# A change to a kernel

A Trainium2 kernel in Tile. Each change is traced through the code before it is run; then its result is given, and at the end why.

## The inputs

From the reference program:

~~~python
D_MODEL = 1024
BATCH = 1
SEQ = 256
DEPTH = 2
HEAD_DIM = 64
EPS = 1e-6
S5_WIDTH = 256
S5_GROUP = 16
S5_GROUPS = S5_WIDTH // S5_GROUP
S5_STATE = 64
CONV_WIDTH = D_MODEL - S5_WIDTH
CONV_HEADS = CONV_WIDTH // HEAD_DIM
CONV_K = 3
IN_EVEN = S5_WIDTH + 3 * CONV_WIDTH
MOBA_HEADS = 4
NSA_HEADS = 12
NSA_KV_HEADS = 2
NSA_GROUP = NSA_HEADS // NSA_KV_HEADS
MOBA_W = MOBA_HEADS * HEAD_DIM
NSA_W = NSA_HEADS * HEAD_DIM
KV_W = NSA_KV_HEADS * HEAD_DIM
IN_ODD = 3 * MOBA_W + NSA_W + 6 * KV_W + 3 * NSA_HEADS
MOBA_BLOCK = 256
MOBA_TOPK = 3
CMP_BLOCK = 32
CMP_STRIDE = 16
CMP_HIDDEN = 256
SEL_BLOCK = 64
SEL_TOPK = 8
WINDOW = 512
Q_BLOCK = 64
FORCED_SCORE = 1e4
N_GROUPS = 4
EXPERTS_PER_GROUP = 4
N_EXPERTS = N_GROUPS * EXPERTS_PER_GROUP
EXPERT_TOPK = 2
EXPERT_FF = 256
kernel_name = 'hybrid_s5_conv_moba_nsa_hmoe'
~~~

The reference program's inputs, by name, type and shape:

~~~text
x: float32 [1, 256, 1024]
ev_norm_mix: float32 [1, 1024]
ev_w_in: float32 [1, 1024, 2560]
ev_w_out: float32 [1, 1024, 1024]
s5_lam_re: float32 [1, 16, 64]
s5_lam_im: float32 [1, 16, 64]
s5_log_dt: float32 [1, 16]
s5_b_re: float32 [1, 16, 64, 16]
s5_b_im: float32 [1, 16, 64, 16]
s5_c_re: float32 [1, 16, 16, 64]
s5_c_im: float32 [1, 16, 16, 64]
s5_d: float32 [1, 256]
s5_w_glu: float32 [1, 256, 256]
conv_w: float32 [1, 3, 768]
conv_b: float32 [1, 768]
od_norm_mix: float32 [1, 1024]
od_w_in: float32 [1, 1024, 2340]
od_w_out: float32 [1, 1024, 1024]
moba_q_norm: float32 [1, 64]
moba_k_norm: float32 [1, 64]
nsa_q_norm: float32 [1, 64]
nsa_kcmp_norm: float32 [1, 64]
nsa_ksel_norm: float32 [1, 64]
nsa_kwin_norm: float32 [1, 64]
cmp_pe_k: float32 [1, 32, 64]
cmp_w1_k: float32 [1, 2048, 256]
cmp_w2_k: float32 [1, 256, 64]
cmp_pe_v: float32 [1, 32, 64]
cmp_w1_v: float32 [1, 2048, 256]
cmp_w2_v: float32 [1, 256, 64]
moe_norm: float32 [2, 1024]
moe_w_group: float32 [2, 1024, 4]
moe_b_group: float32 [2, 4]
moe_w_expert: float32 [2, 1024, 16]
moe_b_expert: float32 [2, 16]
moe_w_gate: float32 [2, 16, 1024, 256]
moe_w_up: float32 [2, 16, 1024, 256]
moe_w_down: float32 [2, 16, 256, 1024]
~~~

## The kernel

This version passes the check below. Parts that the changes do not touch are left out, as marked.

~~~python
import math
from contextlib import ExitStack
import concourse.bass as bass
import concourse.tile as tile
from concourse import mybir
from concourse._compat import with_exitstack
F32 = mybir.dt.float32
F32R = mybir.dt.float32r
BF = mybir.dt.bfloat16
I32 = mybir.dt.int32
AF = mybir.ActivationFunctionType
OP = mybir.AluOpType
AX = mybir.AxisListType
EPS = 1e-6
RND = 12582912.0
LOG2E = 1.4426950408889634
LN2H, LN2L = 0.693359375, -2.12194440e-4
EXPC = (1 / 720, 1 / 120, 1 / 24, 1 / 6, 0.5, 1.0, 1.0)
NEG = -1e30
P = 128
_CST = {}
_SML = {}
_S5 = {}
def _table(d, items):
    o = 0
    for n, w in items:
        d[n] = (o, w)
        o += w
    return o
NCST = _table(_CST, [("tri", 128), ("iota", 64), ("cmask", 128), ("m01", 32), ("blk", 128), ("rep", 192), ("bm", 6),
                     ("least", 16), ("sel", 20)])
NSM0 = 8 * 3 + 12 + 32 + 128
NSML = _table(_SML, [("ldt", 8), ("lr", 8), ("li", 8), ("trig", 12), ("gcol", 32), ("ident", 128),
                     ("d", 2), ("cw", 18), ("cb", 6), ("gain", 6),
                     ("rb", 40), ("wr", 320), ("pe", 32), ("w2", 256)])
NS5 = _table(_S5, [("b", 256), ("c", 256), ("glu", 512)])
EV_SPLIT = 'vvvvvvvvvvvvvvvvvvvv'
EV_STEPS = '0000000001111111111221111000'
EV_CONV = 'vvvvvv'
OD_SPLIT = 'vvvvvvvvvvvvvvppvvpppvvppppppppppppp'
OD_ORDER = 'T0 S3 C1 M3 E2 Q V-1 D'
EV_OUT_POOL = ()
OD_OUT_POOL = (1, 3, 5, 9, 11, 13)
OD_WAIT = {1: 3, 3: 3, 4: 2, 5: 3, 6: 1, 7: 3}
FIX = 6
OD_SLABS = [(0, 512), (512, 292), (804, 512), (1316, 512), (1828, 512)]
@with_exitstack
def tile_trunk(ctx: ExitStack, tc: tile.TileContext, x, cst, sml, s5c, ev_w_in, ev_w_out, od_w_in, od_w_out,
               cw1k, cw1v, w_gate, w_up, w_down, out):
    nc = tc.nc
    pe, ve, ac, po, sy = nc.tensor, nc.vector, nc.scalar, nc.gpsimd, nc.sync
    cpool = ctx.enter_context(tc.tile_pool(name="consts", bufs=1))
    ring = ctx.enter_context(tc.tile_pool(name="ring", bufs=10))
    big = ctx.enter_context(tc.tile_pool(name="big", bufs=1))
    psum = ctx.enter_context(tc.tile_pool(name="psum", bufs=2, space=bass.MemoryType.PSUM))
    def ps(tag, shape, dt=F32):
        return psum.tile(shape, dt, name=tag, tag=tag, bufs={"acc": 3, "mm": 2, "tp": 2, "o": 1}[tag])
    ctx.enter_context(tc.manual_schedule())
    h = big.tile([P, 2, 1024], F32, name="h")
    S = cpool.tile([P, NSML], F32, name="sml")
    C = cpool.tile([P, NCST], F32, name="cst")
    sy.dma_start(S[:, :NSM0], sml[:, :NSM0])
    def load_x(f):
        v = slice(f * 512, (f + 1) * 512)
        sy.dma_start(h[:, :, v], x[:, v].rearrange("(t p) n -> p t n", p=P))
    load_x(0)
    def cs(n):
        o, w = _CST[n]
        return C[:, o:o + w]
    def sm(n):
        o, w = _SML[n]
        return S[:, o:o + w]
    ident = sm("ident")
    zero = cpool.tile([P, P], BF, name="zero")
    ve.memset(zero, 0.0)
    spare = cpool.tile([P, 1], F32, name="spare")
    ve.memset(spare, 1.0)
    gcol = sm("gcol").rearrange("p (i c) -> p i c", i=4)
    def slab():
        return ring.tile([P, 2048], F32, name="slab")
    def load_ev(i, parts=1):
        out = []
        for k in range(2):
            s = slab().rearrange("p (i n) -> p i n", i=2)
            n = 2 // parts
            for m in range(parts):
                o = 4 * i + 2 * k + m * n
                sy.dma_start(s[:, m * n:(m + 1) * n], ev_w_in[o:o + n].rearrange("i p n -> p i n"))
                if o == 0:
                    load_x(1)
            out += [s[:, m].rearrange("p (c n) -> p c n", c=8) for m in range(2)]
        return out
    def load_od(i):
        off, n = OD_SLABS[i]
        out = []
        for k in range(2):
            s = slab()[:, :4 * n]
            sy.dma_start(s, bass.AP(tensor=od_w_in.tensor, offset=od_w_in.offset + off * 1024 + k * 4 * n,
                                    ap=[[8 * n, P], [1, 4 * n]]))
            out.append(s.rearrange("p (c n) -> p c n", c=4))
        return out
    def load_out(src):
        out = []
        for k in range(4):
            s = slab().rearrange("p (c n) -> p c n", c=2)
            sy.dma_start(s, src[k * 2 * P:(k + 1) * 2 * P, :].rearrange("(c p) n -> p c n", p=P))
            out += [s[:, 0], s[:, 1]]
        return out
    def expert(w, l, e):
        return w[l, e] if isinstance(e, int) else w[l, bass.ds(e, 1)].rearrange("o a b -> (o a) b")
    def load_expert(l, e, s=None):
        return [load_half(l, e, m, slab() if s is None else s[m]) for m in range(2)]
    def load_half(l, e, m, s):
        v = s.rearrange("p (k c n) -> p k c n", k=2, c=4)
        for k, w in enumerate((w_gate, w_up)):
            sy.dma_start(v[:, k], expert(w, l, e).rearrange("(p c) f -> p c f", c=8)[:, 4 * m:4 * m + 4])
        return v
    def load_down(l, es):
        out = []
        for e in es:
            s = slab().rearrange("p (c n) -> p c n", c=2)
            sy.dma_start(s, expert(w_down, l, e).rearrange("(p c) d -> p c d", c=2))
            out.append(s)
        return out
    MAGIC = float(0x5F3759DF)
    half = [slice(0, 64), slice(64, 128)]
    def rsq2(pool, y, v, shape, eng=None):
        e = eng or ve
        t = [pool.tile(list(shape), F32, name=f"rsq{i}_{len(shape)}_{shape[-1]}", bufs=2) for i in range(2)]
# ... lines 130 to 139 left out
    def sumsq(ss, t):
        junk = big.tile([P, 1024], BF, name="junk")
        ac.activation(junk, h[:, t], AF.Square, accum_out=ss[:, t:t + 1])
    def rstd(ss, eng=None):
        rs = big.tile([P, 2], F32, name="rs", bufs=2)
        (eng or ve).tensor_scalar(ss, ss, 1.0 / 1024, EPS, op0=OP.mult, op1=OP.add)
        rsq2(big, rs, ss, (P, 2), eng)
        return rs
    def root_rstd(ss, rs):
        e = [big.tile([P, 2], F32, name=f"rt{i}", bufs=2) for i in range(2)]
        ve.scalar_tensor_tensor(ss[:, 0], ss[:, 1], 1.0 / 1024, ss[:, 0], op0=OP.mult, op1=OP.add)
        ac.activation(e[0], ss[:, 0], AF.Sqrt)
        yield
        ve.reciprocal(rs, e[0])
        ve.tensor_tensor(e[1], rs, rs, op=OP.mult)
        ve.scalar_tensor_tensor(e[1], e[1], -0.5, ss[:, 0], op0=OP.mult, op1=OP.mult)
        ve.scalar_tensor_tensor(rs, e[1], 1.5, rs, op0=OP.add, op1=OP.mult)
    def new_ss():
        return big.tile([P, 2], F32, name="ss", bufs=2)
    def split(hi, lo, src, eng=None):
        ac.activation(hi, src, AF.Copy)
        (eng or ve).tensor_tensor(lo, src, hi.bitcast(F32), op=OP.subtract)
    def copy(i, o, s):
        if i % 2:
            ac.activation(o, s, AF.Copy)
        else:
            ve.tensor_copy(o, s)
    def col(v, c):
        return v[:, c * P:(c + 1) * P]
    def h_T(i):
        xh = big.tile([P, 8, 256], F32R, name="xh")
        xl = big.tile([P, 8, 256], F32R, name="xl")
        def steps():
            for c0 in range(0, 8, 2):
                p = ps("acc", [P, 2, 2, P])
                for c in range(2):
                    for t in range(2):
                        pe.transpose(p[:, c, t], col(h[:, t], c0 + c), ident)
                for lo in range(2):
                    for c in range(2):
                        g = gcol[:, i, c0 + c:c0 + c + 1]
                        w = p[:, c].rearrange("p t n -> p (t n)")
                        if lo:
                            ve.scalar_tensor_tensor(xl[:, c0 + c], w, g, xh[:, c0 + c].bitcast(F32), op0=OP.mult,
                                                    op1=OP.subtract)
                        else:
                            ac.activation(xh[:, c0 + c], w, AF.Copy, scale=g)
                yield c0
        return xh, xl, steps()
    def warm(n):
        p = ps("tp", [P, 512])
        for _ in range(n):
            pe.matmul(p.rearrange("p (a n) -> p a n", a=4), zero, zero[:, None, :].to_broadcast([P, 4, P]), start=True,
                      stop=True)
    def late_consts():
        nonlocal identb, trib, cmaskb, onesb, wr
        identb = cpool.tile([P, P], BF, name="identb")
        po.tensor_copy(identb, ident)
        trib = cpool.tile([P, P], BF, name="trib")
        po.tensor_copy(trib, cs("tri"))
        cmaskb = cpool.tile([P, P], BF, name="cmaskb")
        po.tensor_copy(cmaskb, cs("cmask"))
        onesb = cpool.tile([P, P], BF, name="onesb")
        po.memset(onesb, 1.0)
# ... lines 204 to 209 left out
    def even():
        with tc.tile_pool(name="even", bufs=1, reuse_waits="tile") as sp:
            order = [("u", 0), ("u", 1)] + [(k, j) for j in range(6) for k in ("xc", "gc", "gb")]
            W, slabs = {}, {}
            def weights(i):
                if i < 20:
                    wh = sp.tile([P, 8, P], F32R, name="w", bufs=6)
                    wl = sp.tile([P, 8, P], F32R, name="w", bufs=6)
                    W[i] = [wh, wl]
                    if i:
                        parts(i, 0, 8)
            def parts(i, a, b):
                wh, wl = W[i][:2]
                split(wh[:, a:b], wl[:, a:b], slabs[i // 4][i % 4][:, a:b], po if EV_SPLIT[i] == 'p' else ve)
            s5 = S5(sp)
            s5.first()
            slabs[0] = load_ev(0, 2)
            s5.load()
            s5.tail = s5.prep()
            next(s5.tail)
            slabs[1] = load_ev(1)
            sy.dma_start(S[:, NSM0:], sml[:, NSM0:])
# ... lines 232 to 238 left out
            def mm(i, c0, c1):
                if c0 == 0:
                    W[i].append(ps("mm" if i > 1 else "acc", [P, 256]))
                wh, wl, p = W[i]
                for n, (a, b) in enumerate(((wh, xh), (wh, xl), (wl, xh))):
                    for c in range(c0, c1):
                        pe.matmul(p, a[:, c], b[:, c], start=(c == 0 and n == 0), stop=(c == 7 and n == 2))
                return p
# ... lines 247 to 258 left out
            sumsq(ss, 1)
            rs = rstd(ss)
            rB = sp.tile([P, 2, 256], F32, name="rB")
            yh = big.tile([P, 8, 256], F32R, name="yh")
            yl = big.tile([P, 8, 256], F32R, name="yl")
            uT = sp.tile([P, 2, 256], F32, name="uT")
            z = sp.tile([P, 258], F32, name="z")
            ve.memset(z[:, 0:2], 0.0)
            st = {}
            tt = ve.tensor_tensor
            steps = s5.steps(yh, yl)
            at = {i: int(EV_STEPS[i]) for i in range(20)}
            dense = None
            for i, (k, j) in enumerate(order):
# ... lines 273 to 275 left out
                if k == "u":
                    st[j] = p
                    if j:
                        pr = ps("tp", [P, 256])
                        for t in range(2):
                            pe.transpose(pr[:, t * P:(t + 1) * P], rs[:, t:t + 1].to_broadcast([P, P]), ident)
                        ac.activation(rB[:, 0], pr, AF.Copy)
                        ac.activation(rB[:, 1], pr, AF.Square)
                        for t in range(2):
                            tt(uT[:, t], st[t], rB[:, 0], op=OP.mult)
                        s5.shuffle(uT)
                        slabs[4] = load_ev(4)
                        wo = load_out(ev_w_out)
                elif k == "xc":
                    st["xc"] = sp.tile([P, 256], F32, name="xc")
                    tt(st["xc"], p, rB[:, 1], op=OP.mult)
                elif k == "gc":
                    tt(z[:, 2:], p, st["xc"], op=OP.mult)
                    cv = sp.tile([P, 256], F32, name="cv")
                    cw, cb = sm("cw").rearrange("p (k j) -> p k j", k=3), sm("cb")
                    ac.activation(cv, z[:, 0:256], AF.Identity, scale=cw[:, 0, j:j + 1], bias=cb[:, j:j + 1])
                    ve.scalar_tensor_tensor(cv, z[:, 1:257], cw[:, 1, j:j + 1], cv, op0=OP.mult, op1=OP.add)
                    ve.scalar_tensor_tensor(cv, z[:, 2:258], cw[:, 2, j:j + 1], cv, op0=OP.mult, op1=OP.add)
                    (po if EV_CONV[j] == 'p' else ve).tensor_tensor(cv, cv, rB[:, 0], op=OP.mult)
                    st["cv"] = cv
                else:
                    y = sp.tile([P, 256], F32, name="yb", tag="xc")
                    tt(y, p, st["cv"], op=OP.mult)
                    split(yh[:, 2 + j], yl[:, 2 + j], y)
                if i == 17:
                    dense = Dense(lambda: sp.tile([P, 1024], F32R, name="w", bufs=6), 1024,
                                  [((2 + i) % 8, wo[i], 0) for i in range(8)], yh, yl, EV_OUT_POOL)
                if i > 17:
                    dense.weights(2)
                for _ in range(at.get(i, 0)):
                    next(steps)
            go = lambda n: [next(steps) for _ in range(n)]
            bank = {(t, f): ps("o" if t * f else "acc", [P, 512]) for t in range(2) for f in range(2)}
            hooks = {i: (lambda i=i: go(int(EV_STEPS[20 + i]))) for i in range(8)}
            dense.run(0, 8, bank, 2, hooks, 2, 2, router_in)
    class Dense:
        def __init__(s, alloc, n, units, yh, yl, pool):
            s.alloc, s.n, s.units, s.yh, s.yl, s.pool, s.W, s.done = alloc, n, units, yh, yl, pool, {}, 0
        def weights(s, k):
            while s.done < min(k, len(s.units)):
                _, v, o = s.units[s.done]
                wh, wl = s.alloc(), s.alloc()
                ac.activation(wh, v[:, o:o + s.n], AF.Copy)
                (po if s.done in s.pool else ve).tensor_tensor(wl, v[:, o:o + s.n], wh.bitcast(F32), op=OP.subtract)
                s.W[s.done] = wh, wl
                s.done += 1
        def mm(s, i, t, acc, first, last, fs=None):
            c = s.units[i][0]
            wh, wl = s.W[i]
            for m, (a, b) in enumerate(((s.yh, wh), (s.yl, wh), (s.yh, wl))):
                for f in fs or range(s.n // 512):
                    pe.matmul(acc[t, f], a[:, c, t * P:(t + 1) * P], b[:, f * 512:(f + 1) * 512],
                              start=(first and m == 0), stop=(last and m == 2))
        def run(s, i0, i1, acc, ahead, hooks, tail, n_last, last):
            for i in range(i0, i1 - tail):
                s.weights(i + ahead)
                if i in hooks:
                    hooks[i]()
                for t in range(2):
                    s.mm(i, t, acc, i == i0, i == i1 - 1)
            s.weights(i1)
            ac.activation(spare, spare, AF.Sqrt)
            fs = range(s.n // 512)
            for t, bank in [(0, fs)] + [(1, [f]) for f in fs]:
                for i in range(i1 - tail, i1):
                    if t and bank[0] == fs[-1] and i == i1 - n_last:
                        last()
                    s.mm(i, t, acc, i == i0, i == i1 - 1, bank)
                for f in bank:
                    s.add(t, f, acc)
        def add(s, t, f, acc):
            o = s.units[-1][2] if s.n == 512 else f * 512
            v = h[:, t, o:o + 512]
            ve.tensor_tensor(v, v, acc[t, f], op=OP.add)
            if not t or o < 512:
                half_sum(t, o // 512)
            if not t and o:
                x_in["xh"] = big.tile([P, 2, 8, P], F32R, name="xhm", tag="xh")
                first_part(0)
    class S5:
        def __init__(s, sp):
            s.sp = sp
        def first(s):
            sp = s.sp
            s.T = T = lambda n, shape=(P, 8), dt=F32: sp.tile(list(shape), dt, name=n)
# ... lines 366 to 379 left out
                ve.memset(s.rc[:, i, 1:2], c1)
            ve.memset(s.one[:, 0:1], -1.0)
            ve.memset(s.one[:, 1:2], 0.0)
            s.Bk = T("s5Bk", (P, 8, 4, 32))
            s.Z = [T(f"s5Z{i}", (P, 2, 8, 32)) for i in range(2)]
            s.mt = T("s5mt", (P, 8, 64))
            s.Cb = T("s5Cb", (P, 2, 8, 32))
            po.memset(s.Cb, 0.0)
            po.memset(s.Bk, 0.0)
            for v in s.Z:
                po.memset(v, 0.0)
            po.memset(s.mt, 0.0)
            s.dt = T("s5dt")
            r, n, bits, o = T("s5r0"), T("s5n0"), T("s5b0", dt=I32), s.dt
            ts, stt = ve.tensor_scalar, ve.scalar_tensor_tensor
            ve.tensor_copy(s.co[:, 2:, 1:3], sm("trig").rearrange("p (k i) -> p k i", i=2))
            ts(r, sm("ldt"), -150.0, 150.0, op0=OP.max, op1=OP.min)
            ts(n, r, LOG2E, RND, op0=OP.mult, op1=OP.add)
            ts(n, n, -RND, None, op0=OP.add)
# ... lines 399 to 410 left out
            ve.tensor_tensor(s.den, s.den, t3, op=OP.add)
            ve.reciprocal(s.den, s.den)
        def load(s):
            s.cw = s.sp.tile([P, NS5], F32, name="s5c")
            sy.dma_start(s.cw, s5c)
            s.glu = s.cw[:, _S5["glu"][0]:][:, :_S5["glu"][1]]
        def prep(s):
            T = s.T
            v2 = lambda n: s.cw[:, _S5[n][0]:_S5[n][0] + _S5[n][1]].rearrange("p (r a h) -> p r a h", r=2, a=8)
            ts, tt = po.tensor_scalar, po.tensor_tensor
            lr, li, den = sm("lr"), sm("li"), s.den
            o = _SML["lr"][0]
            lam = S[:, o:o + 16].rearrange("p (i a) -> p i a", i=2)
            b2 = lambda v: v[:, None, :].to_broadcast([P, 2, 8])
            rc = lambda i: s.rc[:, i, :, None].to_broadcast([P, 2, 8])
            co = lambda k: s.co[:, k, :, None].to_broadcast([P, 3, 8])
            W = T("s5W", (P, 4, 8))
            v, th, n, q = W[:, 0:4:3], W[:, 3], T("s5n", (P, 2, 8)), T("s5q", (P, 2, 8))
# ... lines 429 to 433 left out
            for i in range(1, 5):
                tt(q, n, rc(i), op=OP.mult)
                tt(v, v, q, op=OP.subtract)
            tt(W[:, 1:3], b2(th), b2(th), op=OP.mult)
            f = T("s5p", (P, 3, 8))
# ... lines 439 to 453 left out
            ts(ab, m, 0.0, 2.0, op0=OP.max, op1=OP.mult)
            tt(ab, ab, m, op=OP.subtract)
            ts(cq, ab, -1.0, 1.0, op0=OP.mult, op1=OP.add)
            ts(sq, ab, -1.0, 2.0, op0=OP.mult, op1=OP.add)
# ... lines 458 to 461 left out
            tt(y2, f[:, 1:3], b2(sq), op=OP.mult)
            tt(U[:, 0], y1[:, 1], y2[:, 0], op=OP.subtract)
            tt(U[:, 1], y1[:, 0], y2[:, 1], op=OP.add)
            s.A = A = T("s5A", (P, 4, 2, 8))
# ... lines 466 to 470 left out
            tt(fz[:, 0], y1[:, 0], y2[:, 1], op=OP.add)
            tt(fz[:, 1], y1[:, 1], y2[:, 0], op=OP.subtract)
            tt(fz, fz, b2(den), op=OP.mult)
            def cmul(o, a, b):
                tt(y1, a, b2(b[:, 0]), op=OP.mult)
                tt(y2, a, b2(b[:, 1]), op=OP.mult)
                tt(o[:, 0], y1[:, 0], y2[:, 1], op=OP.subtract)
                tt(o[:, 1], y1[:, 1], y2[:, 0], op=OP.add)
            cmul(A[:, 1], A[:, 0], A[:, 0])
            b4 = lambda v: v[:, None, None, :].to_broadcast([P, 2, 2, 8])
            tt(x1, A[:, 0:2], b4(A[:, 1, 0]), op=OP.mult)
            tt(x2, A[:, 0:2], b4(A[:, 1, 1]), op=OP.mult)
            tt(A[:, 2:4, 0], x1[:, :, 0], x2[:, :, 1], op=OP.subtract)
            tt(A[:, 2:4, 1], x1[:, :, 1], x2[:, :, 0], op=OP.add)
            s.cc = v2("c")
            s.nci = T("s5nci", (P, 8, 16))
            ts(s.nci, s.cc[:, 1], -1.0, None, op0=OP.mult)
            w12 = s.sp.tile([P, 2, 4, 8, 16], F32, name="s5w", tag="s5X")
            w1, w2 = w12[:, 0], w12[:, 1]
            s.Bc = Bc = T("s5Bc", (P, 4, 2, 8, 16))
            b, bf = v2("b"), lambda c: c[:, None, :, None].to_broadcast([P, 2, 8, 16])
            tt(w1[:, 0:2], b, bf(fz[:, 0]), op=OP.mult)
            tt(w2[:, 0:2], b, bf(fz[:, 1]), op=OP.mult)
            tt(Bc[:, 0, 0], w1[:, 0], w2[:, 1], op=OP.subtract)
            tt(Bc[:, 0, 1], w1[:, 1], w2[:, 0], op=OP.add)
            ak = lambda n, r: A[:, 0:n, r, :, None].to_broadcast([P, n, 8, 16])
            vk = lambda n, v: v[:, None].to_broadcast([P, n, 8, 16])
            for r in range(2):
                tt(w1[:, 0:3], vk(3, Bc[:, 0, r]), ak(3, 0), op=OP.mult)
                tt(w2[:, 0:3], vk(3, Bc[:, 0, 1 - r]), ak(3, 1), op=OP.mult)
                tt(Bc[:, 1:4, r], w1[:, 0:3], w2[:, 0:3], op=OP.add if r else OP.subtract)
            E = T("s5E", (P, 2, 8, 64))
            U2 = T("s5U2", (P, 2, 8))
            cmul(U2, U, U)
            cmul(E[:, :, :, 0], U2, U2)
            e1, e2 = w1.rearrange("p k a h -> p (k a h)"), w2.rearrange("p k a h -> p (k a h)")
            n = 1
            while n < 64:
                g = min(n, 32)
                for j in range(0, n, g):
# ... lines 511 to 513 left out
                    tt(f2, E[:, :, :, j:j + g], last[1], op=OP.mult)
                    tt(E[:, 0, :, n + j:n + j + g], f1[:, 0], f2[:, 1], op=OP.subtract)
                    tt(E[:, 1, :, n + j:n + j + g], f1[:, 1], f2[:, 0], op=OP.add)
                n *= 2
# ... lines 518 to 527 left out
            tt(m2, mag, mag, op=OP.mult)
            tt(m2, m2, m2, op=OP.mult)
            po.tensor_copy(s.mt[:, :, 1:], m2[:, :, None].to_broadcast([P, 8, 63]))
            yield
            s.Oc = Oc = s.sp.tile([P, 4, 2, 8, 16], F32, name="s5Oc", tag="s5Bc")
            for r, (i, j) in enumerate(((s.cc[:, 0], s.nci), (s.nci, s.cc[:, 0]))):
                tt(w1, vk(4, i), ak(4, 0), op=OP.mult)
                tt(w2, vk(4, j), ak(4, 1), op=OP.mult)
                tt(Oc[:, :, r], w1, w2, op=OP.subtract if r else OP.add)
        def shuffle(s, uT):
            sp = s.sp
            s.uT = uT
            uS = sp.tile([P, 2, 4, 64], F32, name="uS")
            ve.tensor_copy(uS, uT.rearrange("p i (c s) -> p i s c", s=4))
            s.u4 = u4 = sp.tile([P, 9, 64], F32, name="u4")
            ve.memset(u4[:, 8], 0.0)
            for k in range(4):
                for m in range(4):
                    sy.dma_start(u4[32 * k:32 * k + 32, m:8:4], uS[32 * m:32 * m + 32, :, 3 - k])
        def spread(s, v, i):
            Z = s.Z[i % 2]
            for q in range(2):
                sl, o = slice(64 * q, 64 * q + 64), slice(16 * q, 16 * q + 16)
                copy(1, Z[sl, :, :, o].rearrange("p r a h -> p (r a) h"), v[sl].rearrange("p r a h -> p (r a) h"))
            return Z
        def steps(s, yh, yl):
# ... lines 554 to 556 left out
            def rows(r):
                for q in range(2):
                    sl, o = slice(64 * q, 64 * q + 64), slice(16 * q, 16 * q + 16)
                    copy(q, s.Bk[sl, :, :, o], s.Bc[sl, :, r].rearrange("p k a h -> p a k h"))
            rows(0)
            for q in range(2):
                sl, o = slice(64 * q, 64 * q + 64), slice(16 * q, 16 * q + 16)
                copy(1, Cb[sl, 0, :, o], s.cc[sl, 0])
                copy(1, Cb[sl, 1, :, o], s.nci[sl])
            yield
            s.ET = T("s5ET", (P, 2, 8, P))
            for r in range(2):
                for a0 in (0, 4):
                    p = ps("tp", [P, 4, P])
                    for a in range(4):
                        pe.transpose(p[:, a], s.Bk[:, a0 + a].rearrange("p k h -> p (k h)"), ident)
                    ac.activation(s.ET[:, r, a0:a0 + 4], p, AF.Copy)
                if r == 0:
                    rows(1)
# ... lines 576 to 580 left out
                    pe.matmul(banks[r][a // 4][:, a % 4], s.ET[:, r, a], u4[:, a * 64:a * 64 + P], start=True, stop=True)
            D = sp.tile([P, 2, 8, 64], F32, name="s5D", tag="s5Bk")
            t12 = sp.tile([P, 2, 2, 8, 64], F32, name="s5t", tag="s5ET")
            for r in range(2):
                for i in range(2):
                    ac.activation(D[:, r, 4 * i:4 * i + 4], banks[r][i][:, :, 0:64], AF.Copy)
            s.K = T("s5K", (P, 2, 4, P))
            Z = [s.spread(s.Bc[:, l], l) for l in range(2)]
            yield
            pk = [ps("tp", [P, 4, P]) for _ in range(2)]
            def lag(l):
                for i in range(2):
                    f = lambda v: v[:, 4 * i:4 * i + 4].rearrange("p a h -> p (a h)")
                    pe.matmul(pk[i][:, l], f(Z[l][:, 0]), f(Cb[:, 0]), start=True, stop=False)
                    pe.matmul(pk[i][:, l], f(Z[l][:, 1]), f(Cb[:, 1]), start=False, stop=True)
            for l in range(2):
                lag(l)
            Z += [s.spread(s.Bc[:, l], l) for l in (2, 3)]
            yield
            for l in (2, 3):
                lag(l)
            for i in range(2):
                tt(s.K[:, i], pk[i], cs("blk")[:, None, :].to_broadcast([P, 4, P]), op=OP.mult)
                ve.scalar_tensor_tensor(s.K[:, i, 0], ident, sm("d")[:, i:i + 1], s.K[:, i, 0],
                                        op0=OP.mult, op1=OP.add)
            next(s.tail, None)
            yield
            turn = lambda o, v, r: tt(o, v, s.E[:, r:r + 1].to_broadcast([P, 2, 8, 64]), op=OP.mult)
            turn(t12[:, 0], D, 0)
            yield
            turn(t12[:, 1], D, 1)
            yield
            tt(D[:, 0], t12[:, 0, 0], t12[:, 1, 1], op=OP.add)
            tt(D[:, 1], t12[:, 0, 1], t12[:, 1, 0], op=OP.subtract)
            yield
            flat = lambda v: v.rearrange("p a c -> p (a c)")
            for r in range(2):
                ve.tensor_tensor_scan(flat(t12[:, 0, r]), flat(s.mt), flat(D[:, r]), 0.0, op0=OP.mult, op1=OP.add)
                yield
            X = T("s5X", (P, 2, 8, 65))
# ... lines 621 to 624 left out
            yield
            tt(X[:, 0, :, 1:], D[:, 0], t12[:, 1, 1], op=OP.subtract)
            tt(X[:, 1, :, 1:], D[:, 1], t12[:, 1, 0], op=OP.add)
            yield
            Z = [s.spread(s.Oc[:, t], t) for t in range(2)]
            yield
            u = s.uT.rearrange("p i (c s) -> p i s c", s=4)
            p = [ps("tp", [P, 4, 64]) for _ in range(2)]
            def out(t):
                for i in range(2):
                    for r in range(2):
                        for m in range(4):
                            sl = slice(32 * m, 32 * m + 32)
                            pe.matmul(p[i][sl, t], Z[t][:, r, 4 * i + m], X[:, r, 4 * i + m, 0:64],
                                      start=False, stop=True, skip_group_check=True, tile_position=(0, 32 * m))
            for i in range(2):
# ... lines 641 to 643 left out
            for t in range(2):
                out(t)
            Z += [s.spread(s.Oc[:, t], t) for t in (2, 3)]
            yield
            for t in (2, 3):
                out(t)
            yT = sp.tile([P, 2, 256], F32, name="s5yT", tag="uS")
# ... lines 651 to 654 left out
            for m in range(2):
                p = ps("tp", [P, 256])
                for k in range(2):
                    pe.matmul(p, glu[:, k, m * P:(m + 1) * P], yT[:, k], start=(k == 0), stop=(k == 1))
                sg = sp.tile([P, 256], F32, name="s5g", tag=f"s5Z{m}")
                ac.activation(sg, p, AF.Sigmoid)
                tt(sg, sg, yT[:, m], op=OP.mult)
                split(yh[:, m], yl[:, m], sg)
            yield
    def odd():
        with tc.tile_pool(name="odd", bufs=1, reuse_waits="tile") as sp:
            T = lambda n, shape, dt=F32, bufs=1, tag=None: sp.tile(list(shape), dt, name=n, bufs=bufs, tag=tag or n)
            tt, ts, tr, stt = ve.tensor_tensor, ve.tensor_scalar, ve.tensor_reduce, ve.scalar_tensor_tensor
            gk_m, gkc, gks, gkw = [sm("gain")[:, i:i + 1] for i in (1, 3, 4, 5)]
            slabs = {0: load_od(0), 2: load_od(2)}
            w1 = []
            for src in (cw1k, cw1v):
                w1.append([])
                for k in range(2):
                    s = slab().rearrange("p (j n) -> p j n", j=8)
                    sy.dma_start(s, src[k * 1024:(k + 1) * 1024, :].rearrange("(j p) n -> p j n", p=P))
                    w1[-1].append(s)
            slabs[1] = load_od(1)
            jobs = []
            def work():
                for j in list(jobs):
                    if next(j, jobs) is jobs:
                        jobs.remove(j)
            pieces = [(0, 0, 256), (0, 256, 256), (1, 0, 292), (2, 0, 256), (2, 256, 256), (3, 0, 256), (3, 256, 256),
                      (4, 0, 256), (4, 256, 256)]
            order = (0, 1, 3, 2, 4, 5, 7, 6, 8)
            W, acc, after = {}, {}, {}
            wtile = lambda: T("w", (P, 584), F32R, 7)
            nq = 0
            def prep(q):
                if q < 36:
                    s, o, n = pieces[order[q // 4]]
                    if s not in slabs:
                        slabs[s] = load_od(s)
                    v = slabs[s][q % 4 // 2][:, 2 * (q % 2):2 * (q % 2) + 2, o:o + n]
                    w = [wtile()[:, :2 * n].rearrange("p (c n) -> p c n", c=2) for _ in range(2)]
                    split(w[0], w[1], v, po if OD_SPLIT[q] == 'p' else ve)
                    W[q] = w
# ... lines 698 to 706 left out
                            acc[i] = [ps("acc", [P, 512])[:, :n] for _ in range(2)]
# ... lines 708 to 720 left out
            def quanta(n):
                for _ in range(n):
                    quantum()
            fl = big.tile([P, 2, 16, 64], F32, name="fl", tag="yh")
# ... lines 725 to 728 left out
            for c in more:
# ... lines 730 to 733 left out
                if c < 4:
                    sumsq(ss, c // 2)
            rs = rstd(ss, po)
            heads = lambda v: v.rearrange("p (h d) -> p h d", h=4)
            def head_rms(i):
                sq = T("sq", (P, 2, 4, 64), tag="hn", bufs=3)
                s, r = T("hss", (P, 2, 4), bufs=2), T("hrs", (P, 2, 4), bufs=2)
                for t in range(2):
                    ac.activation(sq[:, t], heads(acc[i][t]), AF.Square, scale=rs[:, t:t + 1])
                tr(s[:, :, :, None], sq, axis=AX.X, op=OP.add)
                po.tensor_scalar(s, s, 1.0 / 64, EPS, op0=OP.mult, op1=OP.add)
                rsq2(sp, r, s, (P, 2, 4), po)
                po.tensor_tensor(r, r, rs[:, :, None].to_broadcast([P, 2, 4]), op=OP.mult)
                return r
            kS = [T(f"kS{m}", (P, 2, 2, 256), F32R) for m in range(2)]
            kmS = [T(f"kmS{m}", (P, 4, 256), F32R) for m in range(2)]
            def keys(i):
# ... lines 751 to 753 left out
                N = []
# ... lines 755 to 761 left out
                for k in range(2):
                    p = ps("tp", [P, 2, 2, P])
                    for hd in range(2):
                        for t in range(2):
                            pe.transpose(p[:, hd, t], N[k][:, t, hd].rearrange("p c d -> p (c d)"), ident)
                    v = p.rearrange("p h t n -> p h (t n)")
                    if i == 1:
                        (o, lo), g = [s[:, :, k] for s in kS], (gks, gkw)[k]
                    else:
                        (o, lo), g = [s[:, 2 * k:2 * k + 2] for s in kmS], gk_m
                    ac.activation(o, v, AF.Copy, scale=g)
                    stt(lo, v, g, o.bitcast(F32), op0=OP.mult, op1=OP.subtract)
                    yield
# ... lines 775 to 787 left out
                p = ps("tp", [P, 2, 2, P])
# ... lines 789 to 803 left out
            def plain_values(i):
                o = vm if i == 8 else vsw.rearrange("p t b n -> p t (b n)")
                for t in range(2):
                    ac.activation(o[:, t], acc[i][t][:, 0:256], AF.Copy, scale=rs[:, t:t + 1])
                if i == 2:
                    for t in range(2):
                        ac.activation(gates[:, t].rearrange("p b k g -> p (b k g)"), acc[2][t][:, 256:292], AF.Sigmoid,
                                      scale=rs[:, t:t + 1])
                yield
            E = big.tile([P, 2048], F32, name="early", tag="yl")
# ... lines 814 to 828 left out
                    p = ps("tp", [P, 2, 2, P])
# ... lines 830 to 841 left out
                p = ps("tp", [P, 2, P])
# ... lines 843 to 846 left out
                p = ps("tp", [P, P])
# ... lines 848 to 858 left out
                p = ps("tp", [P, 512])
# ... lines 860 to 884 left out
                    p = ps("acc", [P, 512])
# ... lines 886 to 912 left out
                p = ps("tp", [P, 2, 2, P])
# ... lines 914 to 922 left out
            U = [{} for _ in units]
            ready = set()
            O = {}
            def shape(u):
                g, t, k = units[u]
                if g > 5:
                    return [(0, 0), (1, 0)], 256, (t + 1) * P
                if t == 0:
                    return [(0, 0), (0, 1), (1, 0), (1, 1)], P, P
                return [(k, 0), (k, 1)], 256, 256
# ... lines 933 to 948 left out
            def maxima(u):
                parts, w, nk = shape(u)
                mx = U[u]["m"] = T("mx", (P, 4), bufs=3)[:, :len(parts)]
                tr(mx[:, :, None], U[u]["s"].rearrange("p (q n) -> p q n", n=w)[:, :, :nk], axis=AX.X, op=OP.max,
                   negate=True)
            def exps(u):
                parts, w, nk = shape(u)
                su, pr = T("su", (P, 4), bufs=3)[:, :len(parts)], T("pr", (P, 512), bufs=3)
                for q in range(len(parts)):
                    ac.activation(pr[:, q * nk:(q + 1) * nk], U[u]["s"][:, q * w:q * w + nk], AF.Exp,
                                  bias=U[u]["m"][:, q:q + 1], accum_out=su[:, q:q + 1])
                U[u].update(su=su, pr=pr)
# ... lines 961 to 976 left out
            def turned(u):
                parts, w, nk = shape(u)
                n = len(parts) * nk
                p, pT = ps("tp", [P, 512]), T("pT", (P, 512), bufs=3)
                for c in range(n // P):
                    pe.transpose(p[:, c * P:(c + 1) * P], U[u]["pr"][:, c * P:(c + 1) * P], ident)
                ac.activation(pT[:, :n], p[:, :n], AF.Copy)
                U[u]["pT"] = pT
# ... lines 985 to 1024 left out
            yh = big.tile([P, 8, 256], F32R, name="yh")
            yl = big.tile([P, 8, 256], F32R, name="yl")
# ... lines 1027 to 1057 left out
            high = {(t, 0): ps("acc", [P, 512]) for t in range(2)}
            dense.run(8, 16, high, 3, {}, 3, 1, router_in)
    x_in = {}
    def turn_h(t, c0, n, tag, eng):
        q = ps(tag, [P, 4, P])[:, :n]
        for c in range(n):
            pe.transpose(q[:, c], col(h[:, t], c0 + c), ident)
        copy(eng, x_in["xT"][:, c0:c0 + n, t * P:(t + 1) * P], q)
    def half_sum(t, f):
        if t + f == 0:
            x_in["ss"] = big.tile([P, 2, 2], F32, name="ssm")
        junk = big.tile([P, 1024], BF, name="junk")
        ac.activation(junk[:, :512], h[:, t, f * 512:(f + 1) * 512], AF.Square, accum_out=x_in["ss"][:, f, t:t + 1])
    def first_part(t):
        ac.activation(x_in["xh"][:, t], h[:, t].rearrange("k (c p) -> k c p", c=8), AF.Copy)
    def router_in():
        x_in["xT"] = big.tile([P, 8, 256], F32, name="xT", tag="xl")
        turn_h(0, 0, 4, "mm", 0)
    def moe(l, out_of):
        with tc.tile_pool(name=f"moe{l}", bufs=1, reuse_waits="tile") as sp:
            T = lambda n, shape, dt=F32, bufs=1: sp.tile(list(shape), dt, name=n, bufs=bufs)
# ... lines 1079 to 1082 left out
            L = T("L", (P, 2, 20))
            rb = sm("rb").rearrange("p (l n) -> p l n", l=2)[:, l]
            pT = T("pT", (P, 2, P))
            xl = big.tile([P, 2, 8, P], F32R, name="xlm", tag="yh")
            def lo(t, e):
                v = h[:, t].rearrange("k (c p) -> k c p", c=8)
                e.tensor_tensor(xl[:, t], v, xh[:, t].bitcast(F32), op=OP.subtract)
            def logits(t):
                part = ps("acc", [P, P])
                for c in range(8):
                    o, g = 20 * (8 * l + c), 32 * (c % 4)
                    pe.matmul(part[g:g + 32], wr[:, o:o + 32], xT[:, c, t * P:(t + 1) * P], start=(c < 4), stop=(c > 3),
                              tile_position=(0, g))
                copy(t, pT[:, t], part)
# ... lines 1097 to 1105 left out
            rs = big.tile([P, 2], F32, name="rs", bufs=2)
# ... lines 1107 to 1113 left out
                p = ps("tp", [P, 20])
# ... lines 1115 to 1130 left out
            M = T("M", (P, 2, 4, 4), BF)
# ... lines 1132 to 1147 left out
            def places(a, b):
                n, w = b - a, 64 if a < 12 else 32
                o = 64 * a if a < 12 else 768 + 32 * (a - 12)
                for t in range(2):
                    v = sl[:, t, a:b] if a < FIX else sd[:, t, a - FIX:b - FIX]
                    tt(Pm[:, t, o:o + n * w].rearrange("p (e s) -> p e s", e=n), v[:, :, None].to_broadcast([P, n, w]),
                       cs("iota")[:, None, 0:w].to_broadcast([P, n, w]), op=OP.is_equal)
            def turned(o, v):
                x = T("turned", (P, 2, nd, nd))
                tt(x, Q[:, None].to_broadcast([P, 2, nd, nd]), v[:, :, None, :].to_broadcast([P, 2, nd, nd]), op=OP.mult)
                tr(o[:, :, :, None], x, axis=AX.X, op=OP.add)
# ... lines 1159 to 1210 left out
            PT = T("PT", (P, 7, 2, P), F32R)
# ... lines 1212 to 1214 left out
                p = ps("tp", [P, 512])
# ... lines 1216 to 1234 left out
                p = [ps("tp", [P, 2, 256])[:, :, :n_] for c in range(c0, c1, 2)]
# ... lines 1236 to 1247 left out
            def ptrans(g):
                p = ps("tp", [P, 2, 2, P])
                n = 2 if g < 3 else 1
                for jj in range(n):
                    for t in range(2):
                        pe.transpose(p[:, jj, t], pair(t, 2 * g + jj).bitcast(F32), ident)
                ac.activation(PT[:, 2 * g:2 * g + n], p[:, :n], AF.Copy)
            wgu, wd, pgu, ys = {}, {}, {}, {}
            who = {}
            def of(j):
                if j not in who:
                    a, b = (2 * j, 2 * j + 2) if j < 6 else (12, 16)
                    who[j] = [i if i < FIX else nc.values_load(ids[0:1, i - FIX:i - FIX + 1], min_val=FIX, max_val=15,
                                                               engines=(mybir.EngineType.SP,)) for i in range(a, b)]
                return who[j]
# ... lines 1263 to 1276 left out
            def downs(j):
                wd[j] = load_down(l, of(j))
            def up(j, c0=0, c1=8):
                if c0 == 0:
                    pgu[j] = ps("mm", [P, 2, 256])
                p = pgu[j]
                n = len(wgu[j])
                w = P // n
                for c in range(c0, c1):
                    for k in range(n):
                        o = P * (j % 2) + w * k
                        pe.matmul(p[w * k:w * k + w], xgs[j // 2][:, c, o:o + w], wgu[j][k][c // 4][:, :, c % 4],
                                  start=(c == 0), stop=(c == 7), tile_position=(0, w * k))
            def act(j):
                p = pgu.pop(j)
                si = T("si", (P, 256), bufs=2)
                ac.activation(si, p[:, 0], AF.Silu, scale=rsl[:, j:j + 1])
                a = T("act", (P, 2, P), bufs=2)
                ve.scalar_tensor_tensor(a, p[:, 1].rearrange("k (p c) -> k c p", c=2), gs[:, j:j + 1],
                                        si.rearrange("k (p c) -> k c p", c=2), op0=OP.mult, op1=OP.mult)
                return a
            def turn(j, a):
                pt = ps("tp", [P, 2, P])
                for c in range(2):
                    pe.transpose(pt[:, c], a[:, c], ident)
                aT = T("aT", (P, 2, P), bufs=2)
                ve.tensor_copy(aT, pt)
                return aT
            def down(j, f):
                if f == 0:
                    ys[j] = [big.tile([P, 2, 512], F32R, name=n + "p", tag=n) for n in ("xl", "yl")]
                py = ps("acc" if f else "o", [P, 512])
                n = len(wd[j])
                w = P // n
                for c in range(2):
                    for k in range(n):
                        v = slice(w * k, w * k + w)
                        pe.matmul(py[v], aT[:, c, v], wd[j][k][:, c, f * 512:(f + 1) * 512],
                                  start=(c == 0), stop=(c == 1), tile_position=(0, w * k))
                split(ys[j][0][:, f], ys[j][1][:, f], py)
            def scatter(j, f, q=None, first=True, last=True):
                yh, yl = ys[j]
                q = q or [ps("acc", [P, 512]) for t in range(2)]
                for n, v in enumerate((yh, yl)):
                    for t in range(2):
                        pe.matmul(q[t], PT[:, j, t], v[:, f], start=(first and n == 0), stop=(last and n == 1))
                for t in range(2 * last):
                    v = h[:, t, f * 512:(f + 1) * 512]
                    tt(v, v, q[t], op=OP.add)
                    if out_of and j == 6:
                        sy.dma_start(out[t * P:(t + 1) * P, f * 512:(f + 1) * 512], v)
                return q
# ... lines 1329 to 1379 left out
    def overflow(sp, l, xT, sl, Gf, rs, xfree):
        T = lambda n, shape, dt=F32, bufs=1: sp.tile(list(shape), dt, name=n, bufs=bufs)
        tt = ve.tensor_tensor
        G2 = T("G2", (P, 2, 16))
        ve.scalar_tensor_tensor(G2, sl, 65.0, Gf, op0=OP.is_ge, op1=OP.mult)
# ... lines 1385 to 1387 left out
        with tc.For_i(0, 16, 1) as e:
            fw = [big.tile([P, 2048], F32, name="fw0", tag="yl"), xfree.rearrange("p c n -> p (c n)")]
# ... lines 1390 to 1393 left out
                p = ps("acc", [P, 2, 256])
# ... lines 1395 to 1404 left out
                pt = ps("tp", [P, 2, P])
# ... lines 1406 to 1410 left out
            fd = big.tile([P, 2048], F32, name="fd", tag="yl")
# ... lines 1412 to 1414 left out
                    py = ps("acc", [P, 512])
# ... lines 1416 to 1424 left out
def _layout(i):
# ... lines 1426 to 1430 left out
    def hid(v):
        return v.reshape(*v.shape[:-1], P, 8).swapaxes(-1, -2).reshape(v.shape)
    def put(a, table, name, v):
        o, w = table[name]
        a[:, o:o + w] = np.asarray(v, z).reshape(P, w)
# ... lines 1436 to 1460 left out
    put(sml, _SML, "gain", np.stack([np.tile(f[n_][0], 2) for n_ in (
# ... lines 1462 to 1489 left out
def kernel(**inputs):
# ... lines 1491 to 1495 left out
    for name, a in _layout(inputs).items():
        a = np.ascontiguousarray(a)
        arrays[f"in_{name}_dram"] = a
        args.append(nc.dram_tensor(f"in_{name}_dram", a.shape, mybir.dt.from_np(a.dtype), kind="ExternalInput").ap())
    args.append(nc.dram_tensor("out_0_dram", (256, 1024), F32, kind="ExternalOutput").ap())
# ... lines 1501 to 1505 left out
~~~

## The check

Each version is built for the chip and then run in the instruction-level simulator with its race detector on. The run must end, and the outputs must be finite and agree with the reference within bounds. A version can fail by a data race, a semaphore race, a deadlock, NaN or inf, wrong values, a read of memory that it has not written, or a refusal by the build. The simulator fills memory that was never written with NaN and refuses most reads of bytes that still belong to an earlier tile. Tile gives a tile its slot at its first write; tiles of one tag take their slots in the order in which the code first writes them, while other ready work may be reordered; a deadlock over slots is found when the kernel is built. The race detector takes semaphore waits and drains, with what follows from them, as order. Queue order serves between TensorE's matmuls and transposes, except in the row-tile case below; on another engine it does not order a compute instruction's write after an earlier compute instruction's read, whatever the distance. It also counts as data races, when nothing orders them, two engines on one PSUM bank and 32-partition quadrant, reads included; two matmuls from different row tiles of one tiling mode into one bank and quadrant; and two Pool instructions in which different Q7 cores both read or both write the same 16 partitions, the cores being counted from each operand's start partition. A wait on an engine's compute instruction covers its earlier compute instructions. Most reads of SBUF or PSUM bytes last written under another tensor's name are refused, padding included.

## Change 1, to the kernel above

~~~diff
--- before.py
+++ after.py
@@ -35,8 +35,7 @@
                      ("rb", 40), ("wr", 320), ("pe", 32), ("w2", 256)])
 NS5 = _table(_S5, [("b", 256), ("c", 256), ("glu", 512)])
 EV_SPLIT = 'vvvvvvvvvvvvvvvvvvvv'
-EV_STEPS = '0000000001111111111221111000'
-EV_CONV = 'vvvvvv'
+EV_STEPS = '0000000000111111010122211100'
 OD_SPLIT = 'vvvvvvvvvvvvvvppvvpppvvppppppppppppp'
 OD_ORDER = 'T0 S3 C1 M3 E2 Q V-1 D'
 EV_OUT_POOL = ()
@@ -281,6 +280,13 @@
                             pe.transpose(pr[:, t * P:(t + 1) * P], rs[:, t:t + 1].to_broadcast([P, P]), ident)
                         ac.activation(rB[:, 0], pr, AF.Copy)
                         ac.activation(rB[:, 1], pr, AF.Square)
+                        inv = sp.tile([P, 2], F32, name="inv")
+                        ve.reciprocal(inv, rs)
+                        pr = ps("tp", [P, 256])
+                        for t in range(2):
+                            pe.transpose(pr[:, t * P:(t + 1) * P], inv[:, t:t + 1].to_broadcast([P, P]), ident)
+                        s5.rms = big.tile([P, 512], F32, name="rms", tag="junk")[:, :256]
+                        ac.activation(s5.rms, pr, AF.Copy)
                         for t in range(2):
                             tt(uT[:, t], st[t], rB[:, 0], op=OP.mult)
                         s5.shuffle(uT)
@@ -296,7 +302,6 @@
                     ac.activation(cv, z[:, 0:256], AF.Identity, scale=cw[:, 0, j:j + 1], bias=cb[:, j:j + 1])
                     ve.scalar_tensor_tensor(cv, z[:, 1:257], cw[:, 1, j:j + 1], cv, op0=OP.mult, op1=OP.add)
                     ve.scalar_tensor_tensor(cv, z[:, 2:258], cw[:, 2, j:j + 1], cv, op0=OP.mult, op1=OP.add)
-                    (po if EV_CONV[j] == 'p' else ve).tensor_tensor(cv, cv, rB[:, 0], op=OP.mult)
                     st["cv"] = cv
                 else:
                     y = sp.tile([P, 256], F32, name="yb", tag="xc")
@@ -304,7 +309,7 @@
                     split(yh[:, 2 + j], yl[:, 2 + j], y)
                 if i == 17:
                     dense = Dense(lambda: sp.tile([P, 1024], F32R, name="w", bufs=6), 1024,
-                                  [((2 + i) % 8, wo[i], 0) for i in range(8)], yh, yl, EV_OUT_POOL)
+                                  [((2 + i) % 8, wo[i], 0) for i in range(8)], yh, yl, EV_OUT_POOL, rs)
                 if i > 17:
                     dense.weights(2)
                 for _ in range(at.get(i, 0)):
@@ -314,8 +319,9 @@
             hooks = {i: (lambda i=i: go(int(EV_STEPS[20 + i]))) for i in range(8)}
             dense.run(0, 8, bank, 2, hooks, 2, 2, router_in)
     class Dense:
-        def __init__(s, alloc, n, units, yh, yl, pool):
+        def __init__(s, alloc, n, units, yh, yl, pool, scale=None):
             s.alloc, s.n, s.units, s.yh, s.yl, s.pool, s.W, s.done = alloc, n, units, yh, yl, pool, {}, 0
+            s.scale = scale
         def weights(s, k):
             while s.done < min(k, len(s.units)):
                 _, v, o = s.units[s.done]
@@ -351,7 +357,10 @@
         def add(s, t, f, acc):
             o = s.units[-1][2] if s.n == 512 else f * 512
             v = h[:, t, o:o + 512]
-            ve.tensor_tensor(v, v, acc[t, f], op=OP.add)
+            if s.scale is None:
+                ve.tensor_tensor(v, v, acc[t, f], op=OP.add)
+            else:
+                ve.scalar_tensor_tensor(v, acc[t, f], s.scale[:, t:t + 1], v, op0=OP.mult, op1=OP.add)
             if not t or o < 512:
                 half_sum(t, o // 512)
             if not t and o:
@@ -383,12 +392,14 @@
             s.Bk = T("s5Bk", (P, 8, 4, 32))
             s.Z = [T(f"s5Z{i}", (P, 2, 8, 32)) for i in range(2)]
             s.mt = T("s5mt", (P, 8, 64))
+            s.K = T("s5K", (P, 2, 4, P))
             s.Cb = T("s5Cb", (P, 2, 8, 32))
             po.memset(s.Cb, 0.0)
             po.memset(s.Bk, 0.0)
             for v in s.Z:
                 po.memset(v, 0.0)
             po.memset(s.mt, 0.0)
+            po.memset(s.K, 0.0)
             s.dt = T("s5dt")
             r, n, bits, o = T("s5r0"), T("s5n0"), T("s5b0", dt=I32), s.dt
             ts, stt = ve.tensor_scalar, ve.scalar_tensor_tensor
@@ -531,9 +542,12 @@
             yield
             s.Oc = Oc = s.sp.tile([P, 4, 2, 8, 16], F32, name="s5Oc", tag="s5Bc")
             for r, (i, j) in enumerate(((s.cc[:, 0], s.nci), (s.nci, s.cc[:, 0]))):
-                tt(w1, vk(4, i), ak(4, 0), op=OP.mult)
-                tt(w2, vk(4, j), ak(4, 1), op=OP.mult)
-                tt(Oc[:, :, r], w1, w2, op=OP.subtract if r else OP.add)
+                for k in (0, 2):
+                    v = slice(k, k + 2)
+                    a2 = lambda n: A[:, v, n, :, None].to_broadcast([P, 2, 8, 16])
+                    tt(w1[:, v], vk(2, i), a2(0), op=OP.mult)
+                    tt(w2[:, v], vk(2, j), a2(1), op=OP.mult)
+                    tt(Oc[:, v, r], w1[:, v], w2[:, v], op=OP.subtract if r else OP.add)
         def shuffle(s, uT):
             sp = s.sp
             s.uT = uT
@@ -584,7 +598,6 @@
             for r in range(2):
                 for i in range(2):
                     ac.activation(D[:, r, 4 * i:4 * i + 4], banks[r][i][:, :, 0:64], AF.Copy)
-            s.K = T("s5K", (P, 2, 4, P))
             Z = [s.spread(s.Bc[:, l], l) for l in range(2)]
             yield
             pk = [ps("tp", [P, 4, P]) for _ in range(2)]
@@ -600,7 +613,9 @@
             for l in (2, 3):
                 lag(l)
             for i in range(2):
-                tt(s.K[:, i], pk[i], cs("blk")[:, None, :].to_broadcast([P, 4, P]), op=OP.mult)
+                for m in range(4):
+                    sl = slice(32 * m, 32 * m + 32)
+                    ac.activation(s.K[sl, i, :, sl], pk[i][sl, :, sl], AF.Copy)
                 ve.scalar_tensor_tensor(s.K[:, i, 0], ident, sm("d")[:, i:i + 1], s.K[:, i, 0],
                                         op0=OP.mult, op1=OP.add)
             next(s.tail, None)
@@ -659,6 +674,7 @@
                 sg = sp.tile([P, 256], F32, name="s5g", tag=f"s5Z{m}")
                 ac.activation(sg, p, AF.Sigmoid)
                 tt(sg, sg, yT[:, m], op=OP.mult)
+                tt(sg, sg, s.rms, op=OP.mult)
                 split(yh[:, m], yl[:, m], sg)
             yield
     def odd():
~~~

### Trace

1. The hunks in order.
 - Constants: `EV_STEPS` is replaced and `EV_CONV` removed.
 - Branch `u`: `inv` ([P,2]), a second `tp` PSUM tile, and `s5.rms` under tag `junk` of `big`.
 - Branch `gc`: the multiply of `cv` by `rB[:, 0]` goes.
 - `Dense` gains `scale`, given `rs` in `even()`. `add` uses `scalar_tensor_tensor` when it is set.
 - `first()`: `s.K` is allocated here and zeroed on Pool, and its old allocation in `steps` is dropped.
 - `prep` tail: the `Oc` build is cut into halves 0:2 and 2:4.
 - `steps`: the mask multiply becomes four ACT copies per `i` on diagonal 32x32 blocks.
 - End of `steps`: `tt(sg, sg, s.rms, op=OP.mult)`.

2. Algebra of the scaling. Before, `y = p_gb * (conv + cb) * r`, where `z` carries `r*r` through `rB[:, 1]`. Now `y` lacks the last `r`, and `add` computes `acc * rs[:, t] + h`. The projection is linear per token, so the conv rows agree, bias included. The S5 rows already carry their own scale. They are multiplied by 1/r in `sg` and by r in `add`, so they agree too. The operands are right: `rs[:, t:t+1]` is a per-partition scalar for token tile t, and the output partitions are tokens. `rms` must vary along the free dimension, which transposing the broadcast `inv` gives.

3. Legality of `add`. VectorE may take only one tensor input from PSUM. Here `acc[t, f]` is in PSUM, and `v` and the scalar are in SBUF. It writes F32 to SBUF, so it is legal. `rs` has two slots. The next `rs` is the one in `moe`, so the tile from `even` is not displaced while `add` reads it.

4. Does `s5.rms` collide with `junk`? `junk` is 1024 x 2 = 2048 bytes and `[P, 512]` F32 is 2048 bytes, so the slot does not grow. Its earlier tiles are written in `sumsq`, before branch `u`. The next `junk` is in `half_sum`, called from `add` after every hook. All readers of `rms` are traced before it, so no slot cycle arises.

5. Second `tp` tile in branch `u`. The first `pr` is read by two ACT instructions, a copy and a square, and the second `pr` takes the other of two slots. PE writes it and ACT reads it, with Tile's semaphores between. `inv` is written by `ve.reciprocal` before the transposes read it.

6. Diagonal blocks of `K`. For matmul l, the output [128,128] is indexed (a,h) by (a',h'), with 32 columns per a. Off-diagonal 32-blocks must be zero, and `po.memset(s.K, 0.0)` supplies that. Inside a 32-block, could the old `blk` have masked 16x16 parts? `spread` puts half q's data in columns 16q..16q+15 of partitions 64q..64q+63, and `Cb` does the same. Cross terms between q=0 and q=1 therefore multiply zeros. Masking by 32 gives the same numbers. The copies start at partitions 0, 32, 64 and 96 on both sides.

7. `Oc` halves. For k=0, `v` = 0:2 and `a2(n)` = `A[:, 0:2, n]`. For k=2 they are 2:4. `vk(2, i)` broadcasts over two. All four lags are written for both r, as before. `a2` is called in the same trip, so its late binding of `v` does no harm.

8. Step count. How many times is `steps` advanced? The loop over `order` has 20 trips and uses indices 0 to 19. `dense.run(0, 8, bank, 2, hooks, 2, ...)` walks `range(i0, i1 - tail)` = 0..5, so hooks use indices 20 to 25 only.
 - Old string: nine 0, ten 1, two 2 (indices 19, 20), four 1 (21 to 24), three 0. Calls: 10 + 4 + 4 = 18.
 - New string: ten 0, six 1 (10 to 15), then 0, 1, 0, 1 (16 to 19), three 2 (20 to 22), three 1 (23 to 25), two 0. Calls: 6 + 2 + 6 + 3 = 17.
 
 One call fewer.

9. Does the generator need 18? Both call sites use `next(steps)` with no default, so more calls than yields would raise `StopIteration` in the passing kernel. Its last printed statement is a `yield` after the `for m in range(2)` GLU loop. Fewer calls than yields would skip the segment that ends there. The passing kernel needs that segment, so its yields equal its calls: 18. Printed yields number 14: one after the `Cb` copies, three through `K`, two for the turns, one after the `D` combine, two in the scans, two around `X`, two around the `Oc` spreads, and the final one. The other four would lie in left-out lines of `steps`. Left-out lines 273 to 275 of `even` might also advance it, but they are unchanged and the difference of one stays. No hunk adds or removes a `yield`.

10. What is then not traced. The new version stops at the 17th yield. If a `yield` lies in lines 651 to 654, the GLU segment is skipped. If not, `out(2)`, `out(3)` and `yT` are skipped as well. In either case the segment ending in `split(yh[:, m], yl[:, m], sg)` for m = 0, 1 never runs.

11. Who else writes `yh[:, 0:2]` and `yl[:, 0:2]`? The conv branch writes `yh[:, 2 + j]` for j = 0..5, columns 2 to 7. `steps` receives `yh, yl` for columns 0 and 1 only. The Dense units are `((2 + i) % 8, ...)`, so i = 6 has c = 0 and i = 7 has c = 1. They run in the tail: `for i in range(i1 - tail, i1)` gives 6, 7, and `s.mm` reads `a[:, 0, ...]` and `a[:, 1, ...]` of `yh` and `yl`. Those chunks have no writer in this layer, and this is the first `yh` tile. The matmul reads 2 x 256 x 4 = 2048 bytes per partition of each tile that nothing wrote.

12. Remaining places. `EV_CONV` has no other printed use. `s.K` keeps its shape and tag, and only its first write moves earlier. The ACT copies onto Pool's memset are ordered by Tile. The `scale=None` default leaves `odd()` on the old add.

13. Weighing. The scaling algebra, the block copies and the `junk` reuse all close. The new `EV_STEPS` advances the S5 generator 17 times where 18 are needed, so S5's last segment is never issued. The forecast is that the tail matmuls of the even output projection read unwritten `yh`/`yl` chunks 0 and 1, on every schedule. The NaN fill would otherwise spread through `acc` into `h`, but the unwritten read comes first. The remaining doubt is whether this is reported as the read or as the NaN.

Verdict before the run: it reads memory that it has not written, or goes out of bounds (chance of passing: 14 in 100).

### Result

The version read memory that it had not written, or went out of bounds.

~~~text
RuntimeError: Attempt to read data for sbuf tensor yh_405 (id: 71) accessed memory that's uninitialized
~~~

## Trying a fix

Step 11 found this fault. `yh_405` in the message is the even layer's `yh`, whose chunks 0 and 1 the tail matmuls read unwritten. The 17 calls of step 8 must become 18; index 25 supplies the last one before the tail without moving an earlier segment.

~~~diff
--- before.py
+++ after.py
@@ -36,5 +36,5 @@
 NS5 = _table(_S5, [("b", 256), ("c", 256), ("glu", 512)])
 EV_SPLIT = 'vvvvvvvvvvvvvvvvvvvv'
-EV_STEPS = '0000000000111111010122211100'
+EV_STEPS = '0000000000111111010122211200'
 OD_SPLIT = 'vvvvvvvvvvvvvvppvvpppvvppppppppppppp'
 OD_ORDER = 'T0 S3 C1 M3 E2 Q V-1 D'
~~~

Calls become 8 in the loop and 2+2+2+1+1+2 = 10 in the hooks, 18 in all, so the GLU segment writes both chunks before units 6 and 7 read them. That segment now first runs the new multiply by `s.rms`, whose `junk` slot is not reused before `add`. The last two segments share one hook, without another `tp` user between them. Left-out lines and a value fault hidden by the first error remain the risks. Chance of passing: 88 in 100.

The patched version passed the check.

The run confirms that 18 calls clear the unwritten read and that the result agrees with the reference; the patched version was not run on a chip. The patch cures the fault, adds no order and gives up no hunk of the change: it only puts the last two segments into the hook of i = 5. Raising index 24 instead would also make 18 calls. No run tested any one hunk alone, so none is proven by itself.

## Why change 1 failed

The deciding rule is the checker's: bytes that no instruction has written may not be read by a plain matmul. What protected chunks 0 and 1 before the change was only the digit sum of `EV_STEPS` over indices 0 to 25; nothing in `dense.run` checks that the generator has finished. By the code a chip would be harmed too (not run): it would multiply leftover SBUF bytes, and the S5 output would be missing from the projection.

The trace in hindsight. The forecast was right, and by the real cause. Step 8 decided it, and step 11 carried the count to the chunks. Step 9 rested in part on left-out lines: 14 yields are printed, and the other four were inferred from the passing kernel's calls, with unseen lines of `even` granted as a possible further caller. The patched version passes with 18 calls, which supports that inference. The result settles step 13's open doubt: the fault is reported as the uninitialised read, not as NaN. The patched version leaves the scaling, the `rms` tile under `junk`, the block copies into `s.K` and the split `Oc` build unchanged.

To carry over. When a digit string schedules calls of a generator, sum the digits that are really consumed (here indices 0 to 25 of 28) before and after the change. If the sum falls while no `yield` is removed, find which buffers the unissued last segment was to write.
